# A change to a kernel

A Trainium2 kernel in raw Bass. Each change is traced through the code before it is run; then its result is given, and at the end why.

## The inputs

From the reference program:

~~~python
D_MODEL = 1024
BATCH = 1
SEQ = 1024
DEPTH = 1
HEAD_DIM = 64
FOX_HEADS = 8
FOX_WIDTH = FOX_HEADS * HEAD_DIM
MLSTM_HEADS = 8
MLSTM_QK_DIM = 32
MLSTM_V_DIM = 64
MLSTM_QK_WIDTH = MLSTM_HEADS * MLSTM_QK_DIM
MLSTM_V_WIDTH = MLSTM_HEADS * MLSTM_V_DIM
MIX_WIDTH = FOX_WIDTH + MLSTM_V_WIDTH
CONV_WIDTH = 4
FOX_BLOCK = 128
MLSTM_CHUNK = 64
SPLIT_WIDTHS = (FOX_WIDTH, FOX_WIDTH, FOX_WIDTH, FOX_HEADS,
                MLSTM_QK_WIDTH, MLSTM_QK_WIDTH, MLSTM_V_WIDTH,
                MLSTM_HEADS, MLSTM_HEADS, MLSTM_V_WIDTH)
IN_PROJ_WIDTH = sum(SPLIT_WIDTHS)
N_EXPERTS = 32
TOP_K = 4
D_EXPERT = D_MODEL
SWIGLU_ALPHA = 1.702
SWIGLU_LIMIT = 7.0
MOE_BLOCK = 128
NORM_EPS = 1e-5
kernel_name = "hymba_fox_mlstm_moe_layer"
_drawn_inputs = setup_inputs
def setup_inputs(seed: int = 0) -> dict:
    key = jax.random.key(seed)
    ks = jax.random.split(key, 20)
    n = jax.random.normal
    L = DEPTH
    return {
        "x": n(ks[0], (BATCH, SEQ, D_MODEL), jnp.float32),
        "attn_norm_w": 1.0 + 0.02 * n(ks[1], (L, D_MODEL), jnp.float32),
        "w_in": n(ks[2], (L, D_MODEL, IN_PROJ_WIDTH), jnp.float32) * D_MODEL ** -0.5,
        "fox_f_bias": 3.0 + 0.5 * n(ks[3], (L, FOX_HEADS), jnp.float32),
        "fox_q_norm_w": 1.0 + 0.02 * n(ks[4], (L, HEAD_DIM), jnp.float32),
        "fox_k_norm_w": 1.0 + 0.02 * n(ks[5], (L, HEAD_DIM), jnp.float32),
        "fox_out_norm_w": 1.0 + 0.02 * n(ks[6], (L, FOX_WIDTH), jnp.float32),
        "mlstm_conv_w": 0.5 * n(ks[7], (L, CONV_WIDTH, 2 * MLSTM_QK_WIDTH), jnp.float32),
        "mlstm_i_bias": 0.1 * n(ks[8], (L, MLSTM_HEADS), jnp.float32),
        "mlstm_f_bias": 3.0 + 0.5 * n(ks[9], (L, MLSTM_HEADS), jnp.float32),
        "mlstm_out_norm_w": 1.0 + 0.02 * n(ks[10], (L, MLSTM_V_WIDTH), jnp.float32),
        "w_out": n(ks[11], (L, MIX_WIDTH, D_MODEL), jnp.float32) * MIX_WIDTH ** -0.5,
        "moe_norm_w": 1.0 + 0.02 * n(ks[12], (L, D_MODEL), jnp.float32),
        "router_w": n(ks[13], (L, D_MODEL, N_EXPERTS), jnp.float32) * D_MODEL ** -0.5,
        "router_b": 0.01 * n(ks[14], (L, N_EXPERTS), jnp.float32),
        "expert_w_gate_up": n(ks[15], (L, N_EXPERTS, D_MODEL, 2 * D_EXPERT), jnp.float32) * D_MODEL ** -0.5,
        "expert_b_gate_up": 0.01 * n(ks[16], (L, N_EXPERTS, 2 * D_EXPERT), jnp.float32),
        "expert_w_down": n(ks[17], (L, N_EXPERTS, D_EXPERT, D_MODEL), jnp.float32) * D_EXPERT ** -0.5,
        "expert_b_down": 0.01 * n(ks[18], (L, N_EXPERTS, D_MODEL), jnp.float32),
    }
def setup_inputs(seed=0):
    import zlib
    import numpy as np
    out = dict(_drawn_inputs(seed))
    spreads = {}
    factors = {'mlstm_i_bias': 8.0, 'expert_b_gate_up': 8.0, 'expert_b_down': 8.0}
    for name, (base, spread) in spreads.items():
        noise = np.random.default_rng([zlib.crc32(name.encode()), seed]).standard_normal(out[name].shape)
        drawn = base * np.exp(spread * noise) if base else spread * noise
        out[name] = __import__('jax').numpy.asarray(drawn.astype(out[name].dtype))
    for name, factor in factors.items():
        out[name] = (out[name] * factor).astype(out[name].dtype)
    return out
~~~

## The kernel

This version passes the check below. Parts that the changes do not touch are left out, as marked.

~~~python
import math
import concourse.bass as bass
from concourse import mybir
P = 128
D = 1024
S = 1024
TT = S // P
KT = D // P
H = 8
HD = 64
QK = 32
AUG = HD + 2
# ... lines 13 to 16 left out
CH = 512
# ... lines 18 to 30 left out
def layer_kernel(nc, A, out):
# ... lines 32 to 35 left out
    KB = 1024
    A_X = base
# ... lines 38 to 43 left out
        def take(self, name, shape, dt=f32):
            n = 4
            for d in shape[1:]:
                n *= d
            t = nc.alloc_sbuf_tensor_at(name, shape, dt, offset=self.at)
            self.at += (n + 63) // 64 * 64
            assert self.at <= self.end, name
            return t
# ... lines 52 to 69 left out
    before = ext.take("before", [P, P])
# ... lines 71 to 79 left out
    xin = Region(A_W + 48 * KB, 32 * KB).take("xin", [P, TT, D])
# ... lines 81 to 96 left out
    sqr = r1s.take("sqr", [P, D])
# ... lines 98 to 101 left out
    wb1 = r1c.take("wb1", [P, D])
# ... lines 103 to 138 left out
    ps = [bank_pairs[i // 2][:, (i % 2) * CH:(i % 2 + 1) * CH] for i in range(8)]
# ... lines 140 to 146 left out
    dH2 = dram("dH2", [S, D])
# ... lines 148 to 191 left out
    def hi_of(act, t, s_done, s_hi, to):
        act.wait_ge(s_done, t + 1)
        for g in range(2):
            ins = act.activation(to[:, 4 * g:4 * g + 4, tok(t)], ps[2 * (t % 2) + g][:].rearrange("p (k c) -> p k c", k=4), ACT.Copy)
# ... lines 196 to 230 left out
    def stage12():
# ... lines 232 to 234 left out
        s_ss, s_rstd, s_xn, s_tp, s_hi, s_hT = (sem("s1_" + n) for n in ("ss", "rstd", "xn", "tp", "hi", "hT"))
# ... lines 236 to 250 left out
        s_mb, s_exin, s_ex = s2("mb"), s2("exin"), s2("ex")
# ... lines 252 to 264 left out
        with nc.Block() as block:
# ... lines 266 to 386 left out
            def _(pool):
# ... lines 388 to 406 left out
                for t in range(TT):
                    pool.wait_ge(s_ss, t + 1)
                    r = rmsA[:, t:t + 1]
                    inv_root(pool, link, r, r, D).then_inc(s_rstd, 1)
# ... lines 411 to 433 left out
                def weigh_keys(t):
                    pool.wait_ge(s_ktok, t + 1)
                    if t == 0:
                        pool.wait_ge(s_ex, 1)
# ... lines 438 to 441 left out
                def exponents(t):
# ... lines 443 to 456 left out
                def piece(t, s):
                    if t is None:
                        if s == -2:
                            exponents(0)
                        return
                    if s == 5 and t + 1 < TT:
                        exponents(t + 1)
# ... lines 464 to 478 left out
            def _(act):
                link = chain(act, "s1_act")
                def split_hi(n, q):
# ... lines 482 to 487 left out
                    act.activation(WH1[:, 2 * q:2 * q + 2], RW[:, 2 * q:2 * q + 2], ACT.Copy).then_inc(s_whi, 1)
                def squares_in(t):
                    act.wait_ge(s_x[t], 16)
                    if t >= 1:
                        act.wait_ge(s_ss, t)
                    act.activation(sqr[:], xin[:, t], ACT.Square, accum_out=rmsA[:, t:t + 1]).then_inc(s_ss, 1)
# ... lines 494 to 504 left out
                def spread(t):
# ... lines 506 to 509 left out
                    for h in range(H):
                        rows = slice(32 * (h % 4), 32 * (h % 4) + 32)
                        last = act.activation(QZ[rows, h], QKT[rows, h // 4, tok(t)], ACT.Copy)
                    last.then_inc(s_qz, 1)
                def piece(t, s):
                    if t is None:
                        if s == -2:
                            act.wait_ge(s_exin, 1)
                            act.activation(ex[:], ex[:], ACT.Exp).then_inc(s_ex, 1)
                            spread(0)
                        return
                    if s == 1 and t < TT:
# ... lines 522 to 524 left out
                        act.activation(KTOK[:, t % 2].rearrange("p (g c) -> p g c", g=2), pair(1, 2 * CH).rearrange("p (g c) -> p g c", g=2)[:, :, CH - P:CH], ACT.Copy).then_inc(s_ktok, 1)
# ... lines 526 to 548 left out
                act.activation(GH[:], graw[:], ACT.Copy).then_inc(s_ghi, 1)
                for j in range(TT):
# ... lines 551 to 553 left out
                    evict(("mv", j), ACT.Copy)
# ... lines 555 to 558 left out
                for j in range(TT):
# ... lines 560 to 566 left out
                    act.activation(U[:, j // 2, 3 + (j % 2) * CH:3 + (j % 2 + 1) * CH], ps[4 + o % RING][:], ACT.Copy).then_inc(s_free["act"], 1)
# ... lines 568 to 570 left out
                act.activation(cneg[0:H], R[0:H], ACT.Copy, scale=-1.0).then_inc(s_cn, 1)
                for b in range(2):
                    act.wait_ge(s_tr, b + 1)
                    act.activation(TR[:, 4 * b:4 * b + 4, :].rearrange("p t c -> p (t c)"), ps[b][:], ACT.Copy).then_inc(s_e, 1)
                sigmoid(2)
                sigmoid(3)
                def rounded(x):
# ... lines 578 to 584 left out
                    act.activation(parts[:, :, 0 if x[0] == "k" else 1], stage[:, STAGE_OF[x] % SR], ACT.Copy).then_inc(s_hq, 1)
                def keys_out(t):
                    for g in range(2):
                        o = OUT_OF["kt", (t, g)]
                        act.wait_ge(s_out, o + 1)
                        act.activation(KB_[:, 4 * g:4 * g + 4, tok(t)], ps[4 + o % RING][:].rearrange("p (h c) -> p h c", h=4), ACT.Copy).then_inc(s_free["act"], 1)
                for u in range(NL):
# ... lines 592 to 608 left out
                    else:
                        if early_keys(u) is not None:
                            keys_out(early_keys(u))
                        evict((kind, j), ACT.Sigmoid if kind == "mo" else ACT.Copy)
# ... lines 613 to 615 left out
            def _(dve):
# ... lines 617 to 634 left out
                def from_before(t):
                    dve.wait_ge(s_int, t + 1)
                    if t == 0:
                        dve.wait_ge(s_ex, 1)
# ... lines 639 to 963 left out
    TURNS.append(("out", NHEAD - 1))
    TURN_OF = {x: n for n, x in enumerate(TURNS)}
    BY_ACT = {x: n for n, x in enumerate(x for x in TURNS if x[0] != "out")}
    s_wr = [[nc.alloc_semaphore(f"s4_raw{c}{q}") for q in range(4)] for c in range(2)]
    def load_out_weights(sp):
        for c in range(2):
            for q in range(4):
                sp.dma_start(WRAW[c][:, 2 * q:2 * q + 2], w_out[:, 2 * q:2 * q + 2, c * CH:(c + 1) * CH]).then_inc(s_wr[c][q], 16)
    def vin(t):
        return qks[t % 4 // 2][:, 0, 4 * (t % 2):4 * (t % 2) + 4].rearrange("p h a d -> p (h a d)")
    r4 = Region(A_RAW + 32 * KB, 16 * KB)
    wb4 = r4.take("wb4", [P, D])
    xr = r4.take("xr", [P, 2, D])
    h2T = r4.take("h2T", [P, KT, P])
    r4x = Region(A_X, 52 * KB)
    WRAW = [r4x.take("WRAW0", [P, KT, CH])]
    XT = r4x.take("XT", [P, 2, 2, KT, P], f32r)
    WRAW.append(r4x.take("WRAW1", [P, KT, CH]))
    sqr4 = r4x.take("sqr4", [P, D])
    XB = 4
    x1 = Region(A_X + 32 * KB, 16 * KB).take("x1", [P, XB, D])
    idxall = ext.take("idxall", [P, SBMAX + 2, 2], u32)
    tab = ext.take("tab", [1, SSB + 1, 3], i32)
    nblk = ext.take("nblk", [1, 1], i32)
    expert = ext.take("expert", [P, SSB + 1])
    rowkey = ext.take("rowkey", [P, 2])
    E1 = ext.at
# ... lines 991 to 997 stand in the diff
    logits = r4e.take("logits", [P, TT, NE])
    NUM = SBMAX + 4
    r5 = Region(A_X + 52 * KB, 12 * KB)
    m8 = r5.take("m8", [P, TT, 8])
    e4 = r5.take("e4", [P, 2, TOPK])
    negm = r5.take("negm", [P, TT])
    zsum = r5.take("zsum", [P, TT])
    G3 = r5.take("G3", [P, 3, NE], f32r)
    ix8 = r5.take("ix8", [P, TT, 8], u32)
    ixf = r5.take("ixf", [P, TT * TOPK])
    iotaE = r5.take("iotaE", [P, NE])
    iotaR = r5.take("iotaR", [P, UN])
    iotaU = r5.take("iotaU", [P, NUM])
    tokid = r5.take("tokid", [P, TT])
    srow = r5.take("srow", [P, 1])
    onesR = r5.take("onesR", [P, P], f32r)
    beforeR = r5.take("beforeR", [P, P], f32r)
    selS = r5.take("selS", [P, TT, NE], f32r)
    selF = r5.take("selF", [P, TT, NE])
    posf = r5.take("posf", [P, TT * TOPK])
    posu = r5.take("posu", [P, TT * TOPK])
    posr = r5.take("posr", [P, TT * TOPK])
    nb = r5.take("nb", [P, NE])
    be = r5.take("be", [P, NE])
    bs = r5.take("bs", [P, NE])
    le = r5.take("le", [P, NE])
    ns = r5.take("ns", [P, NE])
# ... lines 1025 to 1060 left out
    xg = Region(ext.at + 8 * KB, 8 * KB).take("xg", [P, 2, D])
# ... lines 1062 to 1075 left out
    s_hi, s_w = nc.alloc_semaphore("s6_hi"), nc.alloc_semaphore("s6_w")
    s_sc = nc.alloc_semaphore("s6_rows_back")
    s_ic, s_xg = nc.alloc_semaphore("s6_ic"), [nc.alloc_semaphore(f"s6_xg{h}") for h in range(2)]
    def load_half(sp, c, e, hf):
        for g in range(2):
            ks = slice(hf * HK + 2 * g, hf * HK + 2 * g + 2)
            if c < GU:
                at = (c % 2) * D + (c // 2) * CH
# ... lines 1084 to 1090 left out
    def bias_of(c):
        return b_gu[:, (c % 2) * D + (c // 2) * CH:(c % 2) * D + (c // 2 + 1) * CH]
    def bias_rows(rows, j):
        return rows[:, j * CH:(j + 1) * CH]
    def split_hi(act, i, hf):
        ks = slice(hf * HK, (hf + 1) * HK)
        act.activation(VH[:, i, ks], RAW[:, i, ks], ACT.Copy).then_inc(s_hi, 1)
# ... lines 1098 to 1120 left out
    def token_part(part, h):
        t = T2[:, :, part[h]]
        return t if h == 0 else t.rearrange("p (a j) c -> p a j c", a=2)
    def tokens_hi(act, h, count):
        act.wait_ge(s_xT, count)
        act.activation(token_part(HI, h), turned_rows(h), ACT.Copy).then_inc(s_xhi, 1)
    def tokens_lo(dve, h, count):
        dve.wait_ge(s_xhi, count)
        dve.tensor_tensor(token_part(LO, h), turned_rows(h), token_part(HI, h).bitcast(f32), ALU.subtract).then_inc(s_x, 1)
    def stage3():
        def s3(n):
            return sem("s3_" + n)
        s_ld, s_vl = [[s3(f"ld{i}{b}") for b in range(2)] for i in range(2)], [s3(f"vl{b}") for b in range(4)]
        s_one = s3("one")
        s_fw, s_aug, s_const, s_hots, s_vt = (s3(n) for n in ("outw", "aug", "const", "hots", "vt"))
        s_T, s_ta, s_ka, s_qa = s3("T"), s3("turn_act"), s3("ka"), s3("qa")
        s_mx, s_nmax, s_mcol, s_S, s_P, s_pv = s3("mx"), s3("nmax"), s3("mcol"), s3("S"), s3("P"), s3("pv")
        s_whi = s3("whi")
        s_first = s3("first_queries")
        s_oe, s_o, s_sq, s_fsum, s_mix = s3("oe"), s3("o"), s3("sq"), s3("fsum"), s3("mix")
        def s4(n):
            return sem("s4_" + n)
        held.extend([*s_wr[0], *s_wr[1]])
        s_wb, s_rw, s_xr, s_st = s4("wb"), s4("rw"), [s4("x0"), s4("x1")], [s4("st0"), s4("st1")]
        s_sh = [s4("sh0"), s4("sh1")]
        s_whi1, s_wlo, s_pr, s_x1, s_ss, s_rs, s_h2, s_rT, s_h2T, s_l, s_lg = (s4(n) for n in ("hi", "w", "product", "x1d", "ss", "rs", "h2", "T", "h2T", "l", "lg"))
        s_M, s_mhi, s_mlo, s_rww = s4("M"), s4("mhi"), s4("mlo"), s4("rww")
        def s5(n):
            return sem("s5_" + n)
        s_it, s_on, s_sel, s_rank, s_one_r, s_tok_r, s_one_u, s_list = (s5(n) for n in ("iota", "ones", "sel", "rank", "one_r", "tok_r", "one_u", "list"))
        s_tab, s_tb, s_ix, s_ixz = s5("tabs"), s5("tab_rows"), s5("idx"), s5("idx_zero")
        s_ex, s_zr, s_G, s_gT, s_gt, s_gb, s_yd, s_xo = (s5(n) for n in ("exponents", "inverse_sums", "gates", "gates_turned", "gates_kept", "down_bias", "bias_out", "x1_biased"))
        s_bd, s_bhi, s_blo = s5("down_rows"), s5("down_hi"), s5("down_lo")
        s_braw, s_diag, s_exp, s_bt, s_bT, s_btT = s5("braw"), s5("diag"), s5("expert"), s5("btable"), s5("bturned"), s5("btT")
        HT = TT // 2
        s_wlo0 = s4("w0")
        s_ic0 = s5("first_rows")
        def on_sync(sp):
            def tile(t):
                for i, src in ((1, dQ), (0, dK)):
                    if i == 0 and t < EARLY:
                        continue
                    if i == 0 and t == EARLY:
                        sp.wait_ge(s_vt, TT)
                    if t >= 5:
                        sp.wait_ge(s_T, TURN_OF["prep", t - 2, 2 * i + 1 if t >= EARLY + 2 else 3] + 1)
                    sp.dma_start(qks[t % 2][:, i].rearrange("p h a d -> p (h a d)"), src[tok(t), :]).then_inc(s_ld[i][t % 2], 16)
            tile(3)
            tile(4)
            sp.dma_start(KA[CROW:CROW + 2, :, CH:S].bitcast(f32), dC[:, :, CH:S]).then_inc(s_aug, 16)
            sp.wait_ge(s_hots, 1)
            for h in range(H):
                sp.dma_start(KA[MROW:STK, h].bitcast(f32).rearrange("p (r c) -> p r c", c=P), bc(hots[MROW:STK, h].unsqueeze(1), [2 * H, TT, P])).then_inc(s_aug, 16)
            for t in range(TT):
                if t >= 4:
                    sp.wait_ge(s_vt, t - 3)
                sp.dma_start(vin(t), dV[tok(t), :]).then_inc(s_vl[t % 4], 16)
            sp.dma_start(fw[:], A["fox_out_norm_w"][0].partition_broadcast(P)).then_inc(s_fw, 16)
            for t in range(5, TT):
                tile(t)
            sp.wait_ge(s_S, UNIT_OF[1, H // 2, 0])
            load_out_weights(sp)
            sp.wait_ge(s_vt, TT)
            sp.wait_ge(s_T, TURN_OF["prep", TT - 1, 3] + 1)
            sp.dma_start(wb4[:], A["moe_norm_w"][0].partition_broadcast(P)).then_inc(s_wb, 16)
            sp.dma_start(xr[:, 0], x2[tok(0), :]).then_inc(s_xr[0], 16)
            sp.wait_ge(s_pv, NU)
            sp.wait_ge(s_T, TURN_OF["out", NHEAD - 1] + 1)
            sp.dma_start(rw[:], A["router_w"][0].rearrange("(k p) e -> p k e", p=P)).then_inc(s_rw, 16)
            sp.dma_start(wbT[:], A["moe_norm_w"][0].rearrange("(k p) -> p k", p=P), allow_slow_non_contiguous=True).then_inc(s_rw, 16)
            sp.dma_start(rb[:], A["router_b"][0].partition_broadcast(P)).then_inc(s_rw, 16)
            for g in range(3):
                sp.dma_start(bdr[NE * g:NE * g + NE], b_dn).then_inc(s_bd, 16)
            def finished(u):
                sp.wait_ge(s_xo, u + 1)
                sp.dma_start(out2[tok(u), :], x1[:, u % XB]).then_inc(s_st[u % 2], 16)
            for t in range(TT + 1):
                if 1 <= t < TT:
                    if t >= 2:
                        sp.wait_ge(s_x1, 2 * (t - 1))
                    sp.dma_start(xr[:, t % 2], x2[tok(t), :]).then_inc(s_xr[t % 2], 16)
                if t == 0:
                    for g in range(4):
                        for j in range(2):
                            sp.dma_start(bias_rows(braw[32 * g:32 * g + NE], j), bias_of(j + 2 * (g // 2))).then_inc(s_braw, 16)
                if t == TT - 1:
                    sp.wait_ge(s_M, TT)
                    load(sp, 0, 0)
                    load(sp, 1, 0)
                if t >= 1:
                    sp.wait_ge(s_h2, t)
                    sp.dma_start(dH2[tok(t - 1), :], h2[:, (t - 1) % 2]).then_inc(s_sh[(t - 1) % 2], 16)
                if t >= 3:
                    finished(t - 3)
            sp.wait_ge(s_l, TT)
            load(sp, 2, 0)
            finished(TT - 2)
            finished(TT - 1)
            sp.wait_ge(s_w, 2)
            load(sp, 3, 0)
            for i in range(2):
                sp.wait_ge(s_st[i], 16 * HT)
                sp.wait_ge(s_sh[i], 16 * HT)
        def on_gpsimd(pool):
            link = chain(pool, "s3_pool")
            pool.tensor_copy(causR[:], causal[:])
# ... lines 1227 to 1231 left out
            pool.sem_inc(s_hots, 1)
# ... lines 1233 to 1261 left out
                if n is not None:
                    squares(n)
                    if n >= 1:
                        finish(n - 1)
            finish(NHEAD - 2)
            squares(NHEAD - 1)
            finish(NHEAD - 1)
            pool.wait_ge(s_pv, NU)
            pool.wait_ge(s_S, NU)
            pool.wait_ge(s_T, TURN_OF["out", NHEAD - 1] + 1)
            pool.iota(iotaE[:], pattern=[[1, NE]], base=0, channel_multiplier=0, allow_small_or_imprecise_dtypes=True)
            pool.iota(iotaR[:], pattern=[[1, UN]], base=0, channel_multiplier=0, allow_small_or_imprecise_dtypes=True)
            pool.iota(iotaU[:], pattern=[[1, NUM]], base=0, channel_multiplier=0, allow_small_or_imprecise_dtypes=True)
            pool.iota(srow[:], pattern=[[1, 1]], base=0, channel_multiplier=1, allow_small_or_imprecise_dtypes=True)
            pool.iota(tokid[:], pattern=[[P, TT]], base=-S, channel_multiplier=1, allow_small_or_imprecise_dtypes=True).then_inc(s_it, 1)
            pool.tensor_copy(onesR[:], ones[:])
            pool.tensor_copy(beforeR[:], before[:]).then_inc(s_on, 1)
            pool.memset(absent[:, 0:1], float(S))
            pool.memset(absent[:, 1:2], float(2 * S))
            pool.memset(absent[:, 2:3], float(2 * S + 1)).then_inc(s_ixz, 1)
            pool.wait_ge(s_wb, 16)
            def gates(u):
                pool.wait_ge(s_sel, u + 1)
                pool.wait_ge(s_zr, u + 1)
                link(pool.tensor_scalar(G[:, u], G[:, u], zsum[:, u:u + 1], None, ALU.mult))
                link(pool.tensor_tensor(G[:, u], G[:, u], selF[:, u], ALU.mult))
                if u >= 1:
                    pool.wait_ge(s_gT, u)
# ... lines 1290 to 1301 stand in the diff
                link(inv_root(pool, link, r, r, D))
# ... lines 1303 to 1309 stand in the diff
                link(pool.tensor_scalar(h2[:, t % 2], x1[:, t % XB], r, None, ALU.mult))
# ... lines 1311 to 1321 stand in the diff
            pool.tensor_copy(icur[:, 0:1], idxall[:, 0, 0:1]).then_inc(s_ic0, 1)
            pool.wait_ge(s_ic0, 1)
            gather(pool, 0)
            pool.wait_ge(s_ix, 4)
            pool.tensor_copy(icur[:, 1:2], idxall[:, 0, 1:2]).then_inc(s_ic, 1)
            pool.wait_ge(s_ic, 1)
            gather(pool, 1)
            for i in range(2):
                pool.wait_ge(s_st[i], 16 * HT)
            for j in range(2):
                pool.dma_start(dG[:, j * NE:(j + 1) * NE].rearrange("(t p) e -> p t e", p=P), G[:]).then_inc(s_sc, 16)
        def on_scalar(act):
            def prepared(t, i):
                n = TURN_OF["prep", t, i]
                act.wait_ge(s_T, n + 1)
                g = i % 2
                src = ps[6 + n % 2][:].rearrange("p (h c) -> p h c", h=4)
                if i < 2:
                    act.activation(KB_[:, 4 * g:4 * g + 4, tok(t)], src, ACT.Copy).then_inc(s_ta, 1)
                    return
                if t < 4:
                    act.activation(QA[0:HD, t // 4, 4 * g:4 * g + 4, tok(t % 4)], src[HD:P], ACT.Copy).then_inc(s_first, 1)
                act.activation(QB[:, t // 4, 4 * g:4 * g + 4, tok(t % 4)], src, ACT.Copy).then_inc(s_ta, 1)
            def rows(r):
                n = TURN_OF["rows", r]
                act.wait_ge(s_T, n + 1)
                heads = slice(0, H) if r < 4 else slice(HALF * (r // 8), HALF * (r // 8) + HALF)
                act.activation(QA[CROW:STK, min(r // 4, 1), heads, tok(r % 4)], bc(ps[6 + n % 2][CROW:STK, 0:P].unsqueeze(1), [STK - CROW, heads.stop - heads.start, P]), ACT.Copy).then_inc(s_ta, 1)
# ... lines 1350 to 1356 left out
            def out_of(n):
# ... lines 1358 to 1360 left out
                act.activation(OE[0:VA, n % 2], ps[4 + n % 2][0:VA], ACT.Copy).then_inc(s_oe, 1)
# ... lines 1362 to 1372 left out
            for u in range(NU):
# ... lines 1374 to 1382 left out
                if q is not None:
                    act.wait_ge(s_wr[0][q], 16)
                    act.activation(WH[:, 0, 2 * q:2 * q + 2], WRAW[0][:, 2 * q:2 * q + 2], ACT.Copy).then_inc(s_whi, 1)
            out_of(NHEAD - 1)
            def mixed_hi(t):
                act.wait_ge(s_M, t + 1)
                if t >= 2:
                    act.wait_ge(s_pr, 2 * (t - 1))
                act.activation(XT[:, t % 2, 0].rearrange("p k c -> p (k c)"), pair(1 if t == 0 else 3, D), ACT.Copy).then_inc(s_mhi, 1)
            act.wait_ge(s_S, NU)
            mixed_hi(0)
            for q in range(4):
                act.wait_ge(s_wr[1][q], 16)
                act.activation(WH[:, 1, 2 * q:2 * q + 2], WRAW[1][:, 2 * q:2 * q + 2], ACT.Copy).then_inc(s_whi1, 1)
            def turned_out(t, g):
                act.wait_ge(s_rT, 2 * t + g + 1)
                if t >= 1:
                    act.wait_ge(s_l, t)
                act.activation(h2T[:, 4 * g:4 * g + 4].rearrange("p k c -> p (k c)"), ps[4 + g], ACT.Copy).then_inc(s_h2T, 1)
            def squares_of(t):
                act.wait_ge(s_x1, 2 * t + 2)
                if t >= 1:
                    act.wait_ge(s_ss, t)
                act.activation(sqr4[:], x1[:, t % XB], ACT.Square, accum_out=rmsB[:, t:t + 1]).then_inc(s_ss, 1)
            def exponents(u):
                act.wait_ge(s_sel, u + 1)
                act.activation(e4[:, u % 2], m8[:, u, 0:TOPK], ACT.Exp, bias=negm[:, u:u + 1], accum_out=zsum[:, u:u + 1])
                act.activation(G[:, u], logits[:, u], ACT.Exp, bias=negm[:, u:u + 1]).then_inc(s_ex, 1)
# ... lines 1411 to 1428 stand in the diff
                    turned_out(t - 1, 0)
                    turned_out(t - 1, 1)
                if t >= 2:
                    gates_kept(t - 2)
                if t == 1:
                    act.wait_ge(s_bd, 48)
                    act.activation(bd3[0:3 * NE], bdr[0:3 * NE], ACT.Copy).then_inc(s_bhi, 1)
                if t == 2:
                    act.wait_ge(s_bt, 1)
                    act.wait_ge(s_mix, NHEAD)
                    act.activation(btab[:], braw[:], ACT.Copy).then_inc(s_bt, 1)
                if t == TT - 1:
                    for hf in range(2):
                        act.wait_ge(s_raw[0][hf], 32)
                        split_hi(act, 0, hf)
# ... lines 1444 to 1451 stand in the diff
                split_hi(act, c, hf)
            act.wait_ge(s_pr, 2 * TT)
            split_first(1, 0)
            act.wait_ge(s_bT, 1)
            exponents(TT - 1)
            act.wait_ge(s_ex, TT)
# ... lines 1458 to 1469 stand in the diff
                    act.wait_ge(s_list, t - 1)
                act.activation(tokR[:, t % 2], oneR[:, t % 2], ACT.Copy, scale=tokid[:, t:t + 1]).then_inc(s_tok_r, 1)
            act.wait_ge(s_ixz, 1)
            act.wait_ge(s_list, TT)
            act.activation(idxall[0:UN, :, 0], ps[7][0:UN, 0:SBMAX + 2], ACT.Identity, bias=absent[0:UN, 0:1]).then_inc(s_ix, 1)
            act.activation(idxall[UN:P, :, 0], ps[7][0:UN, 1:SBMAX + 3], ACT.Identity, bias=absent[0:UN, 0:1]).then_inc(s_ix, 1)
            act.activation(idxall[0:UN, :, 1], ps[7][0:UN, 2:SBMAX + 4], ACT.Identity, scale=2.0, bias=absent[0:UN, 1:2]).then_inc(s_ix, 1)
            act.activation(idxall[UN:P, :, 1], ps[7][0:UN, 2:SBMAX + 4], ACT.Identity, scale=2.0, bias=absent[0:UN, 2:3]).then_inc(s_ix, 1)
            for i in range(2):
                act.wait_ge(s_st[i], 16 * HT)
            split_first(2, 0)
            split_first(2, 1)
            for h in range(2):
                tokens_hi(act, h, h + 1)
        def on_vector(dve):
            link = chain(dve, "s3_dve")
            def queries(t, i):
                g = i % 2
                dve.wait_ge(s_ta, BY_ACT["prep", t, i] + 1)
                dve.tensor_copy(QA[0:HD, t // 4, 4 * g:4 * g + 4, tok(t % 4)], QB[HD:P, t // 4, 4 * g:4 * g + 4, tok(t % 4)]).then_inc(s_qa, 1)
            def biggest_of_group(g):
                t, h, n = GROUPS[g]
                dve.wait_ge(s_mx, g + 1)
                if t >= 2 and h == 0:
                    dve.wait_ge(s_mcol, t - 1)
                dve.tensor_reduce(nmax[:, t % 2, h:h + n], group_view(g), X, ALU.max, negate=True).then_inc(s_nmax, 1)
                if h + n == H:
# ... lines 1497 to 1543 left out
                    outputs(n)
                if turned_after(u - 2) is not None:
                    sums(turned_after(u - 2))
                q = split_after(u)
                if q is not None:
                    dve.wait_ge(s_whi, q + 1)
                    dve.tensor_tensor(WL[:, 0, 2 * q:2 * q + 2], WRAW[0][:, 2 * q:2 * q + 2], WH[:, 0, 2 * q:2 * q + 2].bitcast(f32), ALU.subtract).then_inc(s_wlo0, 1)
            def mixed_lo(t):
                dve.wait_ge(s_mhi, t + 1)
                dve.tensor_tensor(XT[:, t % 2, 1].rearrange("p k c -> p (k c)"), pair(1 if t == 0 else 3, D), XT[:, t % 2, 0].bitcast(f32).rearrange("p k c -> p (k c)"), ALU.subtract).then_inc(s_mlo, 1)
            def route(t):
                dve.wait_ge(s_l, t + 1)
                dve.wait_ge(s_rs, t + 1)
                dve.scalar_tensor_tensor(out=logits[:, t], in0=ps[4][:, 0:NE], scalar=rmsB[:, t:t + 1], in1=rb[:], op0=ALU.mult, op1=ALU.add).then_inc(s_lg, 1)
                dve.wait_ge(s_lg, t + 1)
                link(dve.max(m8[:, t], logits[:, t]))
                dve.tensor_scalar(negm[:, t:t + 1], m8[:, t, 0:1], -1.0, None, ALU.mult)
                link(dve.max_index(ix8[:, t], m8[:, t], logits[:, t]))
                ks = slice(t * TOPK, (t + 1) * TOPK)
                link(dve.tensor_copy(ixf[:, ks], ix8[:, t, 0:TOPK]))
                link(dve.tensor_tensor(sel[:, ks], bc(iotaE[:].unsqueeze(1), [P, TOPK, NE]), bc(ixf[:, ks].unsqueeze(2), [P, TOPK, NE]), ALU.is_equal))
                link(dve.tensor_reduce(selF[:, t], sel[:, ks].rearrange("p k e -> p e k"), X, ALU.add))
                dve.tensor_copy(selS[:, t], selF[:, t]).then_inc(s_sel, 1)
            def residual(t, c):
                dve.wait_ge(s_pr, 2 * t + c + 1)
                if c == 0:
                    dve.wait_ge(s_xr[t % 2], 16 * (t // 2 + 1))
                if c == 0 and t >= XB:
# ... lines 1572 to 1577 stand in the diff
            outputs(NHEAD - 1)
            mixed_lo(0)
            sums(NHEAD - 1)
            for q in range(4):
                dve.wait_ge(s_whi1, q + 1)
                ks = slice(2 * q, 2 * q + 2)
                dve.tensor_tensor(WL[:, 1, ks], WRAW[1][:, ks], WH[:, 1, ks].bitcast(f32), ALU.subtract).then_inc(s_wlo, 1)
            dve.wait_ge(s_mix, NHEAD)
            dve.wait_ge(s_rw, 48)
            dve.wait_ge(s_wb, 16)
            dve.wait_ge(s_it, 1)
            dve.tensor_tensor(rw[:], rw[:], bc(wbT[:].unsqueeze(2), [P, KT, NE]), ALU.mult).then_inc(s_rww, 1)
            dve.memset(onesE[:], 1.0)
            link(dve.memset(rowkey[:], -1.0))
            for g in range(4):
                keyed = dve.tensor_scalar(rowkey[32 * g:32 * g + NE, g // 2:g // 2 + 1], srow[32 * g:32 * g + NE], -32.0 * g, None, ALU.add)
            link(keyed)
# ... lines 1595 to 1600 stand in the diff
                residual(t, 1)
                if t == 1:
                    dve.wait_ge(s_braw, 16 * 8)
                    up = braw[:, CH:2 * CH]
                    dve.tensor_scalar(up, up, 1.0, None, ALU.add).then_inc(s_bt, 1)
                if t == 2:
                    dve.wait_ge(s_bhi, 1)
                    low = slice(2 * NE, 3 * NE)
                    dve.tensor_tensor(bd3[low], bdr[low], bd3[low].bitcast(f32), ALU.subtract).then_inc(s_blo, 1)
                if t in (3, 4):
                    dve.wait_ge(s_bt, 2)
                    at = 32 if t == 3 else 96
                    rows = slice(at, at + NE)
                    dve.tensor_tensor(btab[rows], braw[rows], btab[rows].bitcast(f32), ALU.subtract)
                if t >= 1:
                    route(t - 1)
            last = TT - 1
            dve.wait_ge(s_rs, TT)
# ... lines 1619 to 1624 stand in the diff
            dve.wait_ge(s_rank, 1)
            totals = ps[6][:, TT * NE:(TT + 1) * NE]
            link(dve.tensor_scalar(nb[:], totals, 1.0 / UN, (UN - 1.0) / (2 * UN), ALU.mult, ALU.add))
            link(dve.tensor_scalar(nb[:], nb[:], MAGIC, None, ALU.add))
            link(dve.tensor_scalar(nb[:], nb[:], -MAGIC, None, ALU.add))
            link(dve.tensor_scalar(ns[:], nb[:], 1.0 / 3.0, 1.0 / 3.0, ALU.mult, ALU.add))
            link(dve.tensor_scalar(ns[:], ns[:], MAGIC, None, ALU.add))
            link(dve.tensor_scalar(ns[:], ns[:], -MAGIC, None, ALU.add))
            link(dve.scalar_tensor_tensor(out=le[:], in0=ns[:], scalar=3.0, in1=nb[:], op0=ALU.mult, op1=ALU.subtract))
            link(dve.scalar_tensor_tensor(out=nb[:], in0=le[:], scalar=2.0, in1=nb[:], op0=ALU.is_equal, op1=ALU.add))
            link(dve.tensor_tensor_scan(be[:], onesE[:], nb[:], 0.0, ALU.mult, ALU.add))
            link(dve.tensor_tensor(bs[:], be[:], nb[:], ALU.subtract))
            link(dve.scalar_tensor_tensor(out=rank[:], in0=bc(bs[:].unsqueeze(1), [P, TT, NE]), scalar=float(UN), in1=ps[6][:, 0:TT * NE].rearrange("p (t e) -> p t e", e=NE), op0=ALU.mult, op1=ALU.add))
            link(dve.tensor_tensor(prod[:].rearrange("p (t k) e -> p t k e", k=TOPK), sel[:].rearrange("p (t k) e -> p t k e", k=TOPK), bc(rank[:].unsqueeze(2), [P, TT, TOPK, NE]), ALU.mult))
            link(dve.tensor_reduce(posf[:], prod[:], X, ALU.add))
            link(dve.tensor_scalar(posu[:], posf[:], 1.0 / UN, -(UN - 1.0) / (2 * UN), ALU.mult, ALU.add))
            link(dve.tensor_scalar(posu[:], posu[:], MAGIC, None, ALU.add))
            link(dve.tensor_scalar(posu[:], posu[:], -MAGIC, None, ALU.add))
            link(dve.scalar_tensor_tensor(out=posr[:], in0=posu[:], scalar=-float(UN), in1=posf[:], op0=ALU.mult, op1=ALU.add))
            for t in range(TT):
                ks = slice(t * TOPK, (t + 1) * TOPK)
                if t >= 2:
                    dve.wait_ge(s_tok_r, t - 1)
                dve.tensor_tensor(oneR[:, t % 2], bc(iotaR[:].unsqueeze(1), [P, TOPK, UN]), bc(posr[:, ks].unsqueeze(2), [P, TOPK, UN]), ALU.is_equal).then_inc(s_one_r, 1)
# ... lines 1649 to 1654 stand in the diff
            link(dve.tensor_scalar(le[:], se[:], srow[:, 0:1], None, ALU.is_le))
            link(dve.tensor_reduce(entf[:, 0:1], le[:], X, ALU.add))
            link(dve.tensor_scalar(entf[:, 0:1], entf[:, 0:1], float(NE - 1), None, ALU.min))
            dve.tensor_scalar(diag[:], ident[:, 0:SSB + 1], entf[:, 0:1], None, ALU.mult).then_inc(s_diag, 1)
            link(dve.tensor_scalar(hot[:], iotaE[:], entf[:, 0:1], None, ALU.is_equal))
            link(dve.tensor_tensor(ns[:], ns[:], se[:], ALU.subtract))
            link(dve.scalar_tensor_tensor(out=ns[:], in0=ns[:], scalar=3.0, in1=bs[:], op0=ALU.mult, op1=ALU.add))
            link(dve.scalar_tensor_tensor(out=ns[:], in0=srow[:, 0:1].broadcast_to([P, NE]), scalar=3.0, in1=ns[:], op0=ALU.mult, op1=ALU.add))
            link(dve.tensor_tensor(ns[:], ns[:], hot[:], ALU.mult))
            link(dve.tensor_reduce(entf[:, 1:2], ns[:], X, ALU.add))
            link(dve.tensor_tensor(hot[:], be[:], hot[:], ALU.mult))
            link(dve.tensor_reduce(entf[:, 3:4], hot[:], X, ALU.add))
            link(dve.tensor_tensor(entf[:, 2:3], entf[:, 3:4], entf[:, 1:2], ALU.subtract))
            link(dve.tensor_scalar(entf[:, 2:3], entf[:, 2:3], 2.5, None, ALU.is_gt))
            dve.tensor_scalar(entf[:, 1:2], entf[:, 1:2], float(SBMAX - 1), None, ALU.min).then_inc(s_tab, 1)
            dve.tensor_copy(nblk[:], se[0:1, NE - 1:NE]).then_inc(s_blocks, 1)
            dve.wait_ge(s_exp, 1)
            link(dve.tensor_copy(expert[:], ps[2][:, 0:SSB + 1]))
            dve.tensor_scalar(hot_e[:], bc(rowkey[:].unsqueeze(2), [P, 2, P]), expert[:, 0:1], None, ALU.is_equal)
            dve.wait_ge(s_tb, 1)
            dve.tensor_copy(tab[:].rearrange("a s j -> a j s"), ps[3][0:1, 0:3 * UN].rearrange("a (j s) -> a j s", j=3)[:, :, 0:SSB + 1]).then_inc(s_blocks, 1)
            split_lo(dve, 0, 1, 2)
            for h in range(2):
                tokens_lo(dve, h, h + 1)
        def on_tensor(pe):
            def free_turn(n):
                if n >= 2:
                    x = TURNS[n - 2]
# ... lines 1683 to 1813 left out
            def gates_turned(u):
                pe.wait_ge(s_G, u + 1)
                pe.transpose(ps[4][0:3 * NE, P:2 * P], G3[:].bitcast(f32).rearrange("p j e -> p (j e)"), ident[:]).then_inc(s_gT, 1)
            def down_bias(u, c, bank):
                if c == 0:
                    pe.wait_ge(s_gt, u + 1)
                if u == 0 and c == 0:
                    pe.wait_ge(s_blo, 1)
                pe.matmul(bank, GT[0:3 * NE], bd3[0:3 * NE, c * CH:(c + 1) * CH], start=True, stop=True).then_inc(s_gb, 1)
            def project(t, c):
                for k in range(KT):
                    if c == 0 and t >= 3 and k == 2:
                        down_bias(t - 3, 0, ps[5])
                    if c == 0 and t >= 3 and k == 6:
                        pe.wait_ge(s_yd, 2 * (t - 3) + 1)
                        down_bias(t - 3, 1, ps[5])
                    if c == 1 and t >= 2 and k == 4:
                        pe.wait_ge(s_h2T, 2 * (t - 1) + 1)
                        gates_turned(t - 2)
# ... lines 1833 to 1841 left out
            def turn(t, g):
# ... lines 1843 to 1845 left out
                if t >= 2 and g == 0:
                    pe.wait_ge(s_gt, t - 1)
                if t >= 2 and g == 1 and t < TT - 1:
                    pe.wait_ge(s_yd, 2 * (t - 1))
                for i in range(4):
                    k = 4 * g + i
                    last = pe.transpose(ps[4 + g][:, i * P:(i + 1) * P], x1[:, t % XB, k * P:(k + 1) * P], ident[:])
                last.then_inc(s_rT, 1)
            def router(t):
                if t == 0:
                    pe.wait_ge(s_rww, 1)
                if 1 <= t < TT - 1:
                    pe.wait_ge(s_gt, t)
# ... lines 1859 to 1880 left out
            for c in range(2):
                down_bias(TT - 3, c, ps[c])
# ... lines 1883 to 1885 left out
            pe.wait_ge(s_yd, 2 * (TT - 2))
# ... lines 1887 to 1899 left out
            gates_turned(TT - 2)
            for c in range(2):
                down_bias(TT - 2, c, ps[2 + c])
            gates_turned(TT - 1)
            pe.wait_ge(s_btT, 2)
            for c in range(2):
                down_bias(TT - 1, c, ps[c])
# ... lines 1907 to 1927 left out
    def stage6():
# ... lines 1929 to 1960 left out
        def on_sync(sp):
            def wait(s_, value):
                sp.wait_ge(s_, value)
                sp.sem_inc(s_waited, 1)
# ... lines 1965 to 1984 left out
        def on_gpsimd(pool):
            def wait(s_, value):
                pool.wait_ge(s_, value)
                pool.sem_inc(s_waited, 1)
# ... lines 1989 to 2053 left out
            pool.sem_inc(s_hot, 1)
            pool.sem_inc(s_ecur, 1)
# ... lines 2056 to 2059 left out
        def on_scalar(act):
            def act_hi(s, a):
                act.wait_ge(s_aT, s * G2 + (a + 1) * 4)
                act.activation(A2[:, 4 * a:4 * a + 4, HI[0]], ps[4 + a].rearrange("p (k c) -> p k c", k=4), ACT.Copy, scale=1.0 / ALPHA).then_inc(s_ahi, 4)
            def block_hi(s, i):
                act.wait_ge(s_a, s * G2 + (2 + i + 1))
                act.activation(A2[:, i, HI_ALL], qa[:, (i % 2) * HC:(i % 2) * HC + NW], ACT.Copy, scale=1.0 / ALPHA).then_inc(s_ahi, 1)
# ... lines 2067 to 2079 left out
            def narrow(s):
                begin(s)
                act.sem_inc(s_sg, G2)
                act.wait_ge(s_yl, s * 2 + 2)
                act.sem_inc(s_fo, 2)
# ... lines 2085 to 2105 left out
            def wide(s):
# ... lines 2107 to 2126 left out
                for c in range(GU, NCH):
                    act.wait_ge(s_mm, s * N4 + (4 * c + 4))
                    kept, moved = of_left(c)
                    act.activation(lo2[kept], ps[2 * (c % 2) + 1][moved], ACT.Copy).then_inc(s_fo, 1)
# ... lines 2131 to 2133 left out
        def on_vector(dve):
# ... lines 2135 to 2160 left out
            def narrow(s):
                dve.sem_inc(s_clip, G2)
                dve.wait_ge(s_yl, s * 2 + 2)
                dve.sem_inc(s_yl, 2)
                dve.sem_inc(s_half, 2)
# ... lines 2166 to 2215 left out
            dve.sem_inc(s_a, 2)
            dve.sem_inc(s_ev, 2)
            dve.sem_inc(s_act, 2)
            dve.sem_inc(s_yl, 2)
# ... lines 2220 to 2223 left out
        def on_tensor(pe):
            def next_tokens(h, s):
                pe.wait_ge(s_xg[h], s * 16 + 32)
                pe.wait_ge(s_x, s * 2 + 2)
                pe.sem_inc(s_waited, 1)
# ... lines 2229 to 2251 left out
            def narrow(s):
                begin(s)
                for c in range(NCH):
# ... lines 2255 to 2261 left out
                    if c < GU:
                        biased = bias_in(o, c)
                        if c == GU - 1:
                            biased.then_inc(s_bu, 1)
# ... lines 2266 to 2279 left out
            def wide(s):
# ... lines 2281 to 2301 left out
                pe.sem_inc(s_aT, G2)
# ... lines 2303 to 2349 left out
def kernel(**inputs):
# ... lines 2351 to 2360 left out
    out = nc.dram_tensor("out_0", (1, S, D), _mybir.dt.float32, kind="ExternalOutput").ap()
# ... lines 2362 to 2364 left out
~~~

## The check

Each version is built for the chip and then run in the instruction-level simulator with its race detector on. The run must end, and the outputs must be finite and agree with the reference within bounds. A version can fail by a data race, a semaphore race, a deadlock, NaN or inf, wrong values, a read of memory that it has not written, or a refusal by the build. The simulator fills memory that was never written with NaN and refuses most reads of bytes that still belong to an earlier tile. The race detector takes semaphore waits and drains, with what follows from them, as order. Queue order serves between TensorE's matmuls and transposes, except in the row-tile case below; on another engine it does not order a compute instruction's write after an earlier compute instruction's read, whatever the distance. It also counts as data races, when nothing orders them, two engines on one PSUM bank and 32-partition quadrant, reads included; two matmuls from different row tiles of one tiling mode into one bank and quadrant; and two Pool instructions in which different Q7 cores both read or both write the same 16 partitions, the cores being counted from each operand's start partition. A wait on an engine's compute instruction covers its earlier compute instructions. Most reads of SBUF or PSUM bytes last written under another tensor's name are refused, padding included.

## Change 1, to the kernel above

~~~diff
--- before.py
+++ after.py
@@ -991,7 +991,7 @@
     r4e = Region(E1, left - (E1 - A_E))
     h2 = r4e.take("h2", [P, 2, D])
     bdr = Region(r4e.at, 4 * KB).take("bdr", [P, D])
-    yd = r4e.take("yd", [P, D])
+    r4e.take("spare", [P, D])
     bd3 = r4e.take("bd3", [P, D], f32r)
     rw = r4e.take("rw", [P, KT, NE])
     rb = r4e.take("rb", [P, NE])
@@ -1290,12 +1290,6 @@
                 link(pool.tensor_copy(G3[:, 0], G[:, u]))
                 pool.tensor_copy(G3[:, 2], G[:, u])
                 pool.tensor_tensor(G3[:, 1], G[:, u], G3[:, 0].bitcast(f32), ALU.subtract).then_inc(s_G, 1)
-            def biased(u):
-                pool.wait_ge(s_yd, 2 * u + 2)
-                pool.wait_ge(s_rT, 2 * u + 2)
-                if u == TT - 1:
-                    pool.wait_ge(s_h2, TT)
-                pool.tensor_tensor(x1[:, u % XB], x1[:, u % XB], yd[:], ALU.add).then_inc(s_xo, 1)
             for t in range(TT):
                 pool.wait_ge(s_ss, t + 1)
                 r = rmsB[:, t:t + 1]
@@ -1303,7 +1297,6 @@
                 pool.sem_inc(s_rs, 1)
                 if t == TT - 1:
                     gates(t - 1)
-                    biased(t - 2)
                     continue
                 if t >= 2:
                     pool.wait_ge(s_sh[t % 2], 16 * (t // 2))
@@ -1311,11 +1304,7 @@
                 pool.tensor_tensor(h2[:, t % 2], h2[:, t % 2], wb4[:], ALU.mult).then_inc(s_h2, 1)
                 if t >= 1:
                     gates(t - 1)
-                if t >= 2:
-                    biased(t - 2)
             gates(TT - 1)
-            biased(TT - 2)
-            biased(TT - 1)
             for i in range(2):
                 pool.wait_ge(s_sh[i], 16 * HT)
             pool.wait_ge(s_ix, 2)
@@ -1411,18 +1400,9 @@
             def gates_kept(u):
                 act.wait_ge(s_gT, u + 1)
                 act.activation(GT[0:3 * NE], ps[4][0:3 * NE, P:2 * P], ACT.Copy).then_inc(s_gt, 1)
-            def bias_out(u, c, bank):
-                act.wait_ge(s_gb, 2 * u + c + 1)
-                if c == 0 and u >= 1:
-                    act.wait_ge(s_xo, u)
-                act.activation(yd[:, c * CH:(c + 1) * CH], bank, ACT.Copy).then_inc(s_yd, 1)
             for t in range(TT):
-                if t >= 3:
-                    bias_out(t - 3, 0, ps[5])
                 if t >= 2:
                     exponents(t - 2)
-                if t >= 3:
-                    bias_out(t - 3, 1, ps[5])
                 if t + 1 < TT:
                     mixed_hi(t + 1)
                 if t >= 1:
@@ -1444,8 +1424,6 @@
                     turned_out(t, 0)
                 squares_of(t)
             turned_out(TT - 1, 1)
-            for c in range(2):
-                bias_out(TT - 3, c, ps[c])
             exponents(TT - 2)
             def split_first(c, hf):
                 act.wait_ge(s_raw[c][hf], 32)
@@ -1458,12 +1436,8 @@
             for q in range(2):
                 act.activation(btT[:, :, 4 * q:4 * q + 4], ps[q][:, 0:8 * NE].rearrange("p (g i e) -> p g i e", g=2, i=4), ACT.Copy).then_inc(s_btT, 1)
             gates_kept(TT - 2)
-            for c in range(2):
-                bias_out(TT - 2, c, ps[2 + c])
             gates_kept(TT - 1)
             split_first(1, 1)
-            for c in range(2):
-                bias_out(TT - 1, c, ps[c])
             for t in range(TT):
                 act.wait_ge(s_one_r, t + 1)
                 if t >= 2:
@@ -1572,6 +1546,17 @@
                     dve.wait_ge(s_st[t % 2], 16 * ((t - XB) // 2 + 1))
                 cols = slice(c * CH, (c + 1) * CH)
                 dve.tensor_tensor(x1[:, t % XB, cols], xr[:, t % 2, cols], ps[2 * (t % 2) + c], ALU.add).then_inc(s_x1, 1)
+            def biased(u, c, bank):
+                dve.wait_ge(s_gb, 2 * u + c + 1)
+                if c == 0:
+                    dve.wait_ge(s_ss, u + 1)
+                    dve.wait_ge(s_h2, u + 1)
+                    dve.wait_ge(s_rT, 2 * u + 2)
+                x = x1[:, u % XB, c * CH:(c + 1) * CH]
+                added = dve.tensor_tensor(x, x, bank, ALU.add)
+                added.then_inc(s_yd, 1)
+                if c == 1:
+                    dve.sem_inc(s_xo, 1)
             def inverse(u):
                 dve.wait_ge(s_ex, u + 1)
                 dve.reciprocal(zsum[:, u:u + 1], zsum[:, u:u + 1]).then_inc(s_zr, 1)
@@ -1595,6 +1580,9 @@
             for t in range(TT):
                 if t >= 2:
                     inverse(t - 2)
+                if t >= 3:
+                    biased(t - 3, 0, ps[5])
+                    biased(t - 3, 1, ps[5])
                 residual(t, 0)
                 if t + 1 < TT:
                     mixed_lo(t + 1)
@@ -1619,6 +1607,8 @@
             dve.wait_ge(s_sh[last % 2], 16 * (last // 2))
             dve.scalar_tensor_tensor(out=h2[:, last % 2], in0=x1[:, last % XB], scalar=rmsB[:, last:last + 1], in1=wb4[:],
                                      op0=ALU.mult, op1=ALU.mult).then_inc(s_h2, 1)
+            for c in range(2):
+                biased(TT - 3, c, ps[c])
             route(last)
             inverse(TT - 2)
             inverse(TT - 1)
@@ -1649,6 +1639,10 @@
                 if t >= 2:
                     dve.wait_ge(s_list, t - 1)
                 dve.tensor_tensor(oneU[:, t % 2], bc(iotaU[:].unsqueeze(1), [P, TOPK, NUM]), bc(posu[:, ks].unsqueeze(2), [P, TOPK, NUM]), ALU.is_equal).then_inc(s_one_u, 1)
+            for c in range(2):
+                biased(TT - 2, c, ps[2 + c])
+            for c in range(2):
+                biased(TT - 1, c, ps[c])
             split_lo(dve, 0, 0, 1)
             link(dve.tensor_scalar(ns[:, 0:1], ns[:, 0:1], 1.0, None, ALU.max))
             link(dve.tensor_tensor_scan(se[:], onesE[:], ns[:], 0.0, ALU.mult, ALU.add))
~~~

### Trace

1. The diff, hunk by hunk.
 - `yd` is replaced by an unnamed `spare` of the same size in `r4e`.
 - Pool's `biased(u)` is removed. It waited on `s_yd`, `s_rT` and `s_h2`, wrote `x1`, and raised `s_xo` through `.then_inc`.
 - Its calls in the Pool loop and tail go.
 - Act's `bias_out` is removed (waits on `s_gb` and `s_xo`, reads of `ps[5]`, `ps[c]`, `ps[2 + c]`, writes of `yd`, increments of `s_yd`), with its calls in the loop and tail.
 - DVE gains `biased(u, c, bank)`. It waits on `s_gb`, `s_ss`, `s_h2` and `s_rT`, adds a bank into `x1`, raises `s_yd`, and for c = 1 runs `dve.sem_inc(s_xo, 1)`.
 - DVE calls: `biased(t - 3, …, ps[5])` before `residual(t, 0)`, `biased(TT - 3)` before `route(last)`, and the last two tiles after the `oneU` loop.

2. Layout. `spare` is the same [P, D] fp32, 4 KiB, so `bd3` and everything after it keep their offsets. `bdr` still lies over that block and is loaded by sync under its own name. No printed line reads `yd` any more.

3. Legality. `dve.tensor_tensor(x, x, bank, ALU.add)` takes one SBUF and one PSUM input and writes SBUF as [128, 512] fp32. The Trainium skill's PSUM page allows VectorE one PSUM tensor input, so the operands are legal.

4. Does the steady loop deadlock? Trip t = 3: DVE runs `inverse(1)`, then waits for `s_gb` ≥ 1.
 - PE issues `down_bias(0, 0, ps[5])` at k = 2 of `project(3, 0)`, after `s_gt` ≥ 1, which Act's `gates_kept(0)` gave in its trip 2.
 - The XT halves for tile 3 come from `mixed_lo(3)`, in DVE trip 2.
 - DVE's c = 0 add raises `s_yd` to 1. PE at k = 6 waits for exactly 1, then refills `ps[5]`; c = 1 raises `s_yd` to 2.
 - `residual(3, 0)`, which needs the end of that project, comes after both.
 
 Trip t = 4: `residual(4, 0)` needs `s_st[0]` ≥ 16, the store of tile 0, issued in sync's trip 3 after `s_xo` ≥ 1. DVE gave that in its trip 3. The loop advances.

5. The tail.
 - u = 5: `biased(5, c, ps[c])` precedes `route(last)`. PE's printed wait of 12 on `s_yd` follows `down_bias(5)`, and the count 2·6 is reached without `route(last)`.
 - u = 6 and 7: DVE reads `ps[2]`, `ps[3]`, then `ps[0]`, `ps[1]` after the `oneU` loop. That loop needs `s_list`. A PE wait for `s_yd` = 16 ahead of the list matmuls would be a cycle, but PE lines 1907 to 1927 are left out, and no printed line has such a wait.
 - `ps[2]` and `ps[3]` are read again by DVE after `s_exp` and `s_tb`. The diagonal and tables behind them come from later DVE instructions (`s_diag`, `s_tab`), so those inputs exist only after the adds.

6. Waits that left with Act's `bias_out`. Its `s_gb` wait stood before the next `gates_kept`, which overwrites `GT`. Is `GT` still safe from `down_bias(u - 1)`? `gates_kept(u)` waits for `s_gT` ≥ u + 1. At t = 5, `gates_turned(3)` is in `project(5, 1)`, after `down_bias(2)` in `project(5, 0)`. Matmuls finish in order, as the skill's TensorE page states, so the overwrite is ordered. In the tail `gates_turned(6)` follows `down_bias(5)`, and `gates_turned(7)` follows `down_bias(6)`.

7. Waits that left with Pool's `biased`. `s_yd` ≥ 16 used to stand before `gather`, whose `xg` may lie over `spare` and `bd3` (the advance of `ext.at` there is left out). Could `gather(1)` overwrite `bd3` under `down_bias(7)`? `gather` follows `s_ix`, which Act raises after `s_list` ≥ 8. The lists need `tokR`, made by Act after `gates_kept(7)`, hence after `gates_turned(7)`; the printed PE order puts `down_bias(7)` right behind that, with the list work after it. The read is covered.

8. Accesses to `x1` before the new add.
 - Act's square is covered by `s_ss` ≥ u + 1, Pool's scaling by `s_h2` ≥ u + 1, PE's transposes by `s_rT` ≥ 2u + 2.
 - DVE's own residual write is covered through `s_ss`, since `squares_of` waited for `s_x1` ≥ 2u + 2.
 - For u = 7, `h2` is made on DVE itself, and `s_h2` ≥ 8 is waited for.
 
 The c = 1 half stands behind the same waits. These close.

9. Accesses to `x1` after the new add. The store is `sp.wait_ge(s_xo, u + 1)` then `sp.dma_start(out2[tok(u), :], x1[:, u % XB])`. Is `s_xo` = u + 1 a completion signal of the c = 1 add?
 - The lines are `added.then_inc(s_yd, 1)` and, for c = 1, a separate `dve.sem_inc(s_xo, 1)`. The completion increment goes to `s_yd`; `s_xo` is raised by a stand-alone semaphore instruction with no wait between.
 - The skill's PSUM page says semaphore operations run on the sequencer, which waits only until earlier instructions are dispatched, so such an increment can fire while the producer is in flight. An increment attached to the instruction, or on a drain, signals completion; a stand-alone one with no wait or explicit drain between does not.
 - u = 0 at t = 3: c = 0 is complete by the time c = 1's `s_gb` ≥ 2 passes, because PE waited for `s_yd` ≥ 1 first. The c = 1 add is dispatched over 512 columns, then `sem_inc` takes `s_xo` to 1, and sync may pass and read `x1[:, 0, 512:1024]` while DVE writes it.
 - For u = 5 to 7 the c = 0 add is exposed as well, since the banks differ.

10. Does another wait close it? Sync's waits in its loop over t, up to the store of `finished(0)`, are on `s_x1`, `s_h2` and `s_xo`; all but the last concern earlier work. Sync never waits on `s_yd`. The removed form had `.then_inc(s_xo, 1)` on the add itself. The printed `pool.sem_inc(s_rs, 1)` stands behind `link(inv_root(...))`, and stage 6's `dve.sem_inc(s_yl, 2)` behind a wait; this one stands behind neither. If the detector took the increment as covering the queue's earlier instructions, the store would be ordered; the skill's statement goes against that.

11. Weighing. Banks, `GT`, `bd3` and the counts close on printed lines, except the unseen PE tail. What stays open is the store of `x1` against the c = 1 add, present for every tile from the first trip that uses it. The forecast is a data race on `x1` between the DVE write and the output DMA, with the doubt resting on how the stand-alone increment is modelled.

Verdict before the run: it fails with a data race (chance of passing: 24 in 100).

### Result

The version failed with a data race.

~~~text
RaceCondition: Single-core race (core 0)
READ(x1_139) without proper synchronization with prior op WRITE(x1_139) which is DVE instruction #466, but this READ is only synchronized with DVE instructions through #465. The current op is SDMA packets on HWDGE queue of SP (qSPDynamicHW) engines 0,1,2,3,4,5,6,7,8,9,10,11,12,13,14,15 (#183 on engine 0).
Prior Instruction I-6351 : DVE TensorTensor wait:S[s5_down_bias]>=2 out=[dt.float32@x1_139_set+512:[[4096, 128], [1, 512]]] in=[dt.float32@x1_139_set+512:[[4096, 128], [1, 512]], dt.float32@banks4_5_set+512:[[1024, 128], [1, 512]]] op=AluOpType.add  update:S[s5_bias_out]++1
Current Instruction I-3615 :  SP DMACopy wait:S[s5_x1_biased]>=1 out=[dt.float32@out_0_set:[[1024, 128], [1, 1024]]] in=[dt.float32@x1_139_set:[[4096, 128], [1, 1024]]] queue=qSPDynamicHW mode=Copy oob_is_err=True cce_op=AluOpType.bypass single_packet=False ant_dge_precooked=True  update:S[s4_st0]+=16
~~~

## Trying a fix

Step 9 found it: DVE #466 is the c = 1 add of tile 0, which raises `s5_bias_out` (`s_yd`); the SP store waits only for `s5_x1_biased` (`s_xo`) ≥ 1, covering DVE through #465. The stand-alone increment needs a completion wait before it.

~~~diff
--- before.py
+++ after.py
@@ -1557,4 +1557,5 @@
                 added.then_inc(s_yd, 1)
                 if c == 1:
+                    dve.wait_ge(s_yd, 2 * u + 2)
                     dve.sem_inc(s_xo, 1)
             def inverse(u):
~~~

The c = 1 add brings `s_yd` to exactly 2u + 2, and only DVE raises it, so the wait can end and orders both halves before `s_xo` and the store. Calls run in rising u, tail included, so no later increment precedes the wait. The doubt is what the first race hid: a left-out PE wait for `s_yd` = 16 before the list matmuls would deadlock, or a bank of tiles 6 and 7 may be reused early. Neither seems likely. Chance of passing: 77 in 100.

The patched version passed the check.

The run confirms that with `dve.wait_ge(s_yd, 2 * u + 2)` before `dve.sem_inc(s_xo, 1)` the store follows both adds, and that the check finds no second fault; the patched version was not run on a chip. The patch cures the fault and keeps the change whole. It gives up letting DVE's queue run on behind each c = 1 add. The store in `finished` could wait for `s_yd` instead. The forecast's doubts about a PE wait and bank reuse were guesses at left-out lines.

## Why change 1 failed

The deciding rule is on the Trainium skill's PSUM page: an increment on a sequencer instruction, with no wait or explicit drain between, can fire while the engine instruction is in flight; one attached to the producer, or one on a drain, signals completion. Before the change, Pool's add carried `.then_inc(s_xo, 1)` itself, so `finished(u)` waited for the add. By the same page a chip could store half-updated rows too (not run).

The trace in hindsight. The forecast was right, by the right cause. Steps 9 and 10 decided it and hold: the bare increment does not cover the add, and no other wait in sync does. The message settles the doubt left in steps 10 and 11 about how the detector takes such an increment. Step 5's worry about a wait for `s_yd` = 16 ahead of the list matmuls rested on left-out lines; the patched version keeps the same DVE order of adds and the same counts of `s_yd` and passes, so no such cycle exists. Step 4 credits both XT halves of tile 3 to `mixed_lo(3)`, but the high half is written by Act's `mixed_hi(3)`, for which `mixed_lo(3)` waits; its conclusion stands. Step 7 left the placement of `xg` to left-out lines, though its ordering came from printed ones. Neither step 5 nor step 7 hid a second fault.

To carry over. When an add moves to another engine and must signal two waiters, check that each semaphore is raised by the add itself or a later compute instruction of its engine, or behind a wait for it or an explicit drain; a `sem_inc` issued right behind it, with no wait for the add, does not announce its completion.
